# A change to a kernel

A Trainium2 kernel in raw Bass. Each change is traced through the code before it is run; then its result is given, and at the end why.

## The inputs

From the reference program:

~~~python
D_MODEL = 1024
BATCH = 1
SEQ = 512
DEPTH = 1
MEM_LEN = 256
RET_HEADS = 4
RET_HEAD_DIM = 128
RET_WIDTH = RET_HEADS * RET_HEAD_DIM
DIFF_HEADS = 4
DIFF_HALF_DIM = 64
DIFF_V_DIM = 2 * DIFF_HALF_DIM
DIFF_WIDTH = DIFF_HEADS * DIFF_V_DIM
MIX_WIDTH = RET_WIDTH + DIFF_WIDTH
IN_COLS = 4 * RET_WIDTH + 3 * DIFF_WIDTH
MEM_HEADS = 4
MEM_HEAD_DIM = D_MODEL // MEM_HEADS
D_FF = 2816
CHUNK = 128
Q_BLOCK = 128
EPS = 1e-6
NEG_BIG = -1e30
NEG_INF = -1e30
BIG = 1e30
NSA_HEADS = 16
NSA_GROUPS = 4
NSA_HPG = NSA_HEADS // NSA_GROUPS
NSA_DH = 64
NSA_SCALE = NSA_DH ** -0.5
CMP_BLOCK = 32
CMP_STRIDE = 16
CMP_HIDDEN = 128
SEL_BLOCK = 64
SEL_TOPK = 16
N_LOCAL_FORCED = 2
WINDOW = 512
SEL_QBLOCK = 32
WIN_QBLOCK = 128
ML_HEADS = 4
ML_DH = 128
ML_CHUNK = 64
CONV_WIDTH = 4
MEM_DH = 128
MEM_SCALE = MEM_DH ** -0.5
D_FF_2 = -(-8 * D_MODEL // (3 * 256)) * 256
N_BRANCH = 3
NSA_Q = NSA_HEADS * NSA_DH
NSA_KV = NSA_GROUPS * NSA_DH
ML_W = ML_HEADS * ML_DH
def setup_inputs(seed=0):
    out = dict(first_inputs(seed))
    for name, value in second_inputs(seed + 1).items():
        if name != "x":
            out[name + "_2"] = value
    return out
def setup_inputs(seed=0):
    import zlib
    import numpy as np
    out = dict(_drawn_inputs(seed))
    spreads = {}
    factors = {'norm_ffn1': 3.304,
     'ret_norm': 5.545,
     'diff_q_norm': 4.184,
     'diff_k_norm': 4.155,
     'diff_norm': 3.497,
     'norm_mem_q': 8.0,
     'norm_mem_kv': 8.0,
     'mem_q_norm': 8.0,
     'mem_k_norm': 8.0,
     'norm_ffn2': 6.054,
     'cmp_pe_k_2': 64.0,
     'ml_conv_b_2': 28.545,
     'g_mem_2': 5.377,
     'cmp_w1_k_2': 5.018,
     'cmp_w2_k_2': 5.064,
     'cmp_pe_v_2': 8.0,
     'ml_head_g_2': 8.0}
    for name, (base, spread) in spreads.items():
        noise = np.random.default_rng([zlib.crc32(name.encode()), seed]).standard_normal(out[name].shape)
        drawn = base * np.exp(spread * noise) if base else spread * noise
        out[name] = __import__('jax').numpy.asarray(drawn.astype(out[name].dtype))
    for name, factor in factors.items():
        out[name] = (out[name] * factor).astype(out[name].dtype)
    return out
~~~

## The kernel

This version passes the check below. Parts that the changes do not touch are left out, as marked.

~~~python
from contextlib import ExitStack, contextmanager
import numpy as np
import concourse.bass as bass
from concourse import mybir
F32 = mybir.dt.float32
ACT = mybir.ActivationFunctionType
ALU = mybir.AluOpType
AX = mybir.AxisListType
P = 128
D = 1024
T = 512
M = 256
KD = D // P
TT = T // P
MT = M // P
FF = 2816
KF = FF // P
KH = KF // 2
EPS = 1e-6
NEG = -1e30
HEADS = 4
CMP_L, CMP_S, CMP_N = 32, 16, 31
GROUPS = 4
LAM_INIT = 0.2
SLOTS = 6
G_FFN1, G_MIX, G_MEMQ, G_MEMKV, G_FFN2, G_OUT, G_PRE2, G_MEM2, G_POST2, G_PREF2, G_POSTF2 = range(0, 88, 8)
C_RET, C_DQ, C_DK, C_DN = 88, 89, 90, 91
C_MQ, C_MK = 92, 94
C_LAM = 96
C_HEAD = 100
C_HEADN = 11
C_GATEB = C_HEAD + HEADS * C_HEADN
C_PE = C_GATEB + 8
NPAR = C_PE + CMP_L
K_ID, K_ONE, K_BLK = 0, 128, 256
K_BASE = 384
K_CAUS = 0
K_CAUST = 512
K_CUM = 1024
K_CADD = 1536
K_CMUL = K_CADD + TT * CMP_N
K_SEL = K_CMUL + TT * CMP_N
NTAB = K_SEL + HEADS * P
NORM = dict(stats=1, free3=1, rcp=1, rinv=1, hs=KD)
SQUARES = dict(squares=KD, sums=KD, cleared=1)
CLEAR = dict(cleared=1)
RESCALE = dict(stats=1, free3=1, rcp=1, rinv=1, xs=KD, squares=KD, sums=KD, cleared=1)
FFN_UP = dict(products=4, free0=2, free1=2)
FFN_DOWN = dict(products=4, xs=2, squares=2, sums=2)
FFN_DOWN_Z = dict(products=4, free0=1, free1=1, squares=2, sums=2)
OUT_X = dict(products=4, xs=4, squares=4, sums=4)
OUT_Z = dict(products=4, free0=2, free1=2, squares=4, sums=4)
ADD_Z = dict(stats=1, free3=1, rcp=1, rinv=1, dve=KD, xs=KD, squares=KD, sums=KD, cleared=1)
ADD_Z_LAST = dict(stats=1, free3=1, rcp=1, rinv=1, dve=KD, xs=KD)
MEM_NORM = dict(stats=1, free3=1, rcp=1, rinv=1, mems=1)
RET = dict(products=4, free0=2, free1=1, free2=1, strips=1, scores=4, free4=2, free5=2, outs=1, free7=1,
           stats=2, free3=2, sqs=1, rcp=1, rinv=1, dve=1, cats=1)
LAM = dict(stats=1, free3=1, dve=3)
DIFF = dict(products=3, free0=1, free1=1, free2=1, strips=1, stats=3, free3=3, sqs=3, rcp=3, rinv=3,
            scores=8, free4=4, free5=4, negmax=8, exps=8, dve=16, probs=4, turned=4, free6=4,
            outs=1, free7=1, cats=1)
MEM1 = dict(products=6, free0=2, free1=2, free2=1, stats=2, free3=2, sqs=2, rcp=2, rinv=2, qks=4,
            scores=4, free4=2, free5=2, negmax=4, exps=4, dve=4, probs=4, turned=4, free6=4,
            outs=2, free7=2)
NJ = 32
NSA_PRE = dict(stats=1, free3=1, turned=1, free6=1)
NSA = dict(products=5, free0=2, free1=2, free2=1, heads=1, twins=1, stats=2, free3=2,
           scores=8 + NJ, free4=4 + NJ // 2, free5=4 + NJ // 2, cmps=4, negmax=NJ, exps=4 + NJ,
           dve=20 + NJ, probs=4 + NJ, turned=2 + 4 + NJ, free6=2 + 4 + NJ, outs=2, free7=2)
GATES = dict(gates=1, acts=5, free2=1, dve=4, stats=2, free3=2, turned=1, free6=1)
SPREAD = dict(scores=8, free4=4, free5=4)
ML = dict(products=4, free0=2, free1=1, free2=1, heads=1, dve=15, convs=2, exps=4, scores=4, free4=2,
          free5=2, outs=1, turned=1, free6=1, free7=1, sqs=1, stats=1, free3=1, rcp=1, rinv=1, cats=1)
MEM2 = dict(products=3, free0=1, free1=1, free2=1, scores=4, free4=2, free5=2, negmax=4, exps=4,
            dve=4, probs=4, turned=4, free6=4, outs=1, free7=1)
MERGE = dict(products=6, free0=3, free1=3, dve=2)
STREAM = [
# ... lines 78 to 86 left out
    def __init__(self):
        self.base = {**{f"free{b}": 1 for b in range(8)}, "cats": 1, "xs": 1}
        self.turn, self.events = None, {}
    def at(self, name, more=0):
        value = self.base.get(name, 0) + more
        if self.turn is not None and self.events.get(name, 0):
            value = self.turn * self.events[name] + value
        return value
    def past(self, events, turns=1):
        for name, k in events.items():
            self.base[name] = self.base.get(name, 0) + k * turns
        for slot in range(SLOTS):
            if slot in range(events.get("products", 0)):
                self.base[f"loads{slot}"] = self.base.get(f"loads{slot}", 0) + turns
    @contextmanager
    def turns(self, engine, turns, events):
        with engine.Fori(0, turns) as i:
            self.turn = i
            self.events = {**events, **{f"loads{s}": 1 for s in range(events["products"])}}
            yield i
        self.turn, self.events = None, {}
        self.past(events, turns)
def build(nc, xT, memT, mem2T, par, con, tab, headtab, w8, w11, w4, gatew, cmpw1, cmpw2, outT):
    with ExitStack() as ctx:
        def sb(name, *shape):
            return ctx.enter_context(nc.sbuf_tensor(name, [P, *shape], F32))
        def sem(name):
            return ctx.enter_context(nc.semaphore(name))
        bank = [ctx.enter_context(nc.psum_tensor(f"bank{b}", [P, 512], F32)) for b in range(8)]
# ... lines 116 to 121 left out
        params = sb("params", NPAR)
# ... lines 123 to 127 left out
        sq = sb("sq", 2, T)
        sqh = sb("sqh", 2, T)
        var = sb("var", T)
        rc = sb("rc", T)
        rinv = sb("rinv", T)
        silu = sb("silu", 3, T)
        qs = sb("qs", 2, T)
        ks = sb("ks", 2, T)
        vs = sb("vs", T)
        PT = sb("PT", TT, T)
        sc = sb("sc", 2, T)
        ex = sb("ex", 3, T)
        strip = sb("strip", T)
        lanes = sb("lanes", 64)
# ... lines 142 to 153 left out
        o_sb = sb("o_sb", 2, T)
# ... lines 155 to 164 left out
        le = lanes[:, 16:18]
        lprod = lanes[:, 18:20]
        maxs = lanes[:, 20:22]
        cmx, csum, cgate = lanes[:, 24:28], lanes[:, 28:32], lanes[:, 32:36]
        x_loaded = sem("x_loaded")
        params_loaded = sem("params_loaded")
        consts_loaded = sem("consts_loaded")
# ... lines 172 to 175 left out
        strips = sem("head_strip_loaded")
        twins = sem("key_twins_copied")
        stored = sem("stored")
        free = [sem(f"bank{b}_free") for b in range(8)]
        products = sem("panel_products")
        stats = sem("sums_over_partitions")
        scores = sem("scores_made")
        turned = sem("probs_turned")
        outs = sem("attention_out")
        gates_made = sem("gates_made")
        rcp = sem("reciprocal_mean_square")
        hs = sem("h_tiles")
        xs = sem("x_tiles")
        negmaxs = sem("negated_maxima")
        probs = sem("probabilities")
        cmps = sem("shifted_compressed_scores")
        cats = sem("head_outputs")
        mems = sem("memory_normed")
        qks = sem("queries_keys_normed")
        dves = sem("vector_steps")
        rinvs = sem("inverse_rms")
        squares = sem("squares")
        sqs = sem("head_squares")
# ... lines 199 to 201 left out
        sums = sem("square_sums")
        cleared = sem("sum_cleared")
        heads = sem("head_tables")
        zeros_set = sem("zeros_set")
        block = ctx.enter_context(nc.Block())
        @block.sync
        def _(sp):
            n = Counts()
            panel = {8: 0, KH: 0, 4: 0}
            source = {8: w8, KH: w11, 4: w4}
            before = 4
            for phase, (turns, events, ktiles) in enumerate(STREAM):
                c = len(ktiles)
                per = {k: ktiles.count(k) for k in set(ktiles)}
                first = 0
                if phase == 0:
                    for j in range(c):
                        sp.dma_start(slot[j][:, 0:8, :], w8[j]).then_inc(loaded[j], 16)
                    n.past(events)
                    panel[8] += c
                    first = 1
                with n.turns(sp, turns - first, events) as i:
                    for j, k in enumerate(ktiles):
                        sp.wait_ge(products, n.at("products", j + 1 - min(c, before)))
                        at = panel[k] + ktiles[:j].count(k) + i * per[k]
                        src = source[k][bass.ds(at, 1)].rearrange("a p k c -> p (a k) c")
                        sp.dma_start(slot[j][:, 0:k, :], src).then_inc(loaded[j], 16)
                for k in per:
                    panel[k] += per[k] * (turns - first)
                before = c
            n.past(ADD_Z_LAST)
            done = TOTAL["xs"] - KD
            for k in range(KD):
                sp.wait_ge(xs, done + k + 1)
                sp.dma_start(outT[k], x[:, k, :]).then_inc(stored, 16)
            sp.wait_ge(stored, 16 * KD)
        @block.gpsimd
        def _(pool):
            n = Counts()
            for z in (pc[:, :, :], hidv[:, :, :], vb[:, :, :], xp[:, :, 0:3]):
                last = pool.memset(z, 0.0)
            last.then_inc(zeros_set, 1)
            def clear_sum(stat):
                pool.wait_ge(stats, n.at("stats", stat))
                pool.memset(ssum[:, :], 0.0).then_inc(cleared, 1)
            def add_square(k, parity, width=T):
                pool.wait_ge(squares, n.at("squares", k + 1))
                pool.wait_ge(sums, n.at("sums", k))
                pool.tensor_tensor(ssum[:, 0:width], ssum[:, 0:width], sq[:, parity, 0:width],
                                   ALU.add).then_inc(sums, 1)
            def sum_tiles(stat, width=T):
                clear_sum(stat)
                pool.wait_ge(cleared, n.at("cleared", 1))
                for k in range(KD):
                    add_square(k, k % 2, width)
            def sum_in_turns(turns, events, per):
                with n.turns(pool, turns, events):
                    for k in range(per):
                        add_square(k, k % 2)
            def cleared_before_turns():
                clear_sum(0)
                n.past(CLEAR)
                pool.wait_ge(cleared, n.at("cleared"))
            def ffn(down, per):
                n.past(FFN_UP, KF // 2)
                cleared_before_turns()
                sum_in_turns(4, down, per)
# ... lines 269 to 314 left out
        def _(pe):
            n = Counts()
            def panel(j, out, moving, stationary_tokens=False, k0=0, ks_=KD, start=True, stop=True, ready=None):
                pe.wait_ge(loaded[j], 16 * n.at(f"loads{j}", 1))
                if stationary_tokens:
                    for t in range(moving.shape[2] // P):
                        for k in range(ks_):
                            mm = pe.matmul(out(t), moving[:, k, t * P:(t + 1) * P], slot[j][:, k, :],
                                           start=(k == 0), stop=(k == ks_ - 1))
                else:
                    for k in range(ks_):
                        if ready is not None:
                            pe.wait_ge(hs, ready - KD + k + 1)
                        mm = pe.matmul(out, slot[j][:, k, :], moving[:, k0 + k, :],
                                       start=(start and k == 0), stop=(stop and k == ks_ - 1))
                mm.then_inc(products, 1)
            def emptied(b, more=0):
                pe.wait_ge(free[b], n.at(f"free{b}", more))
            def stat(k, matrix, *sources):
                emptied(3, k)
                width = sources[0].shape[1]
                for a, s in enumerate(sources):
                    mm = pe.matmul(bank[3][:, 0:width], matrix, s, start=(a == 0),
                                   stop=(a == len(sources) - 1))
                mm.then_inc(stats, 1)
            def norm(width=T):
                pe.wait_ge(sums, n.at("sums"))
                stat(0, ones, ssum[:, 0:width])
# ... lines 343 to 359 left out
            def out_product(events, moving, ready_sem, ready):
                with n.turns(pe, 2, events):
                    for j in range(4):
                        if "xs" in events:
                            pe.wait_ge(xs, n.at("xs", j - 1))
                        else:
                            emptied(j % 2, j // 2)
                        pe.wait_ge(ready_sem, ready)
                        panel(j, bank[j % 2][:, :], moving)
            def scores_of(k, lhs, rhs, width):
                b = 4 + k % 2
                emptied(b, k // 2)
                for a in range(len(lhs)):
                    mm = pe.matmul(bank[b][:, 0:width], lhs[a], rhs[a], start=(a == 0), stop=(a == len(lhs) - 1))
                mm.then_inc(scores, 1)
            def turn_probs(k, tile, source, p):
                pe.wait_ge(probs, n.at("probs", p))
                emptied(6, k)
                for b in range(tile):
                    mm = pe.transpose(bank[6][:, b * P:(b + 1) * P], source[:, b * P:(b + 1) * P], ident)
                mm.then_inc(turned, 1)
            def causal_out(out, values, start=True):
                for j in range(TT):
                    mm = pe.matmul(out[:, j * P:T], values(j), PT[:, j, j * P:T], start=(start and j == 0),
                                   stop=(start and j == TT - 1), skip_group_check=not start)
                return mm
# ... lines 386 to 455 left out
            with n.turns(pe, HEADS, MEM1):
# ... lines 457 to 467 left out
                emptied(2)
                for c in range(2):
                    panel(4 + c, lambda t: bank[2][:, t * M + c * P:t * M + (c + 1) * P], memh, True)
                pe.wait_ge(qks, n.at("qks", 4))
                emptied(2, 1)
                for s in range(TT + 2):
                    if s < TT:
# ... lines 475 to 671 left out
        def _(act):
# ... lines 673 to 680 left out
            act.dma_start(w2[:, :], cmpw2).then_inc(cmp_loaded, 16)
            def square(k, parity, source, first=False):
                if not (first and k < 2):
                    act.wait_ge(sums, n.at("sums", k - 1))
                act.activation(sq[:, parity, 0:source.shape[1]], source, ACT.Square).then_inc(squares, 1)
            def root(k):
                act.wait_ge(rcp, n.at("rcp", k + 1))
                act.activation(rinv[:, :], rc[:, :], ACT.Sqrt).then_inc(rinvs, 1)
            def head_square(k, half, source, read):
                act.wait_ge(stats, n.at("stats", read))
                act.activation(sqh[:, half, 0:source.shape[1]], source, ACT.Square).then_inc(sqs, 1)
            def copy(out, source, b, scale=1.0):
                act.activation(out, source, ACT.Copy, scale=scale).then_inc(free[b], 1)
            def x_squares(turns, events, per):
                with n.turns(act, turns, events) as i:
                    for k in range(per):
                        act.wait_ge(xs, n.at("xs", k + 1))
                        square(k, k % 2, x[:, bass.ds(i * per + k, 1), :].rearrange("p a t -> p (a t)"))
            def z_squares(turns, events, per, z, panels_each):
                with n.turns(act, turns, events) as i:
                    for k in range(per):
                        b = k % 2
                        act.wait_ge(products, n.at("products", panels_each * (k + 1)))
                        square(k, k % 2, bank[b][:, :])
                        copy(z[:, bass.ds(i * per + k, 1), :].rearrange("p a t -> p (a t)"), bank[b][:, :], b)
            def norm():
                root(0)
                n.past(NORM)
            def ffn_up():
                with n.turns(act, KF // 2, FFN_UP):
                    for u in range(2):
                        act.wait_ge(products, n.at("products", 2 * u + 1))
                        act.wait_ge(free[1], n.at("free1", u - 1) if u else n.at("free1"))
                        act.activation(silu[:, u, :], bank[0][:, :], ACT.Silu).then_inc(free[0], 1)
            def ffn():
                ffn_up()
                n.past(CLEAR)
                x_squares(4, FFN_DOWN, 2)
                norm()
            def exponential(k, width):
                act.wait_ge(negmaxs, n.at("negmax", k + 1))
                act.activation(ex[:, k % 3, 0:width], sc[:, k % 2, 0:width], ACT.Exp, bias=negmax[:, k % 2:k % 2 + 1],
                               accum_out=esum[:, k % 3:k % 3 + 1]).then_inc(exps, 1)
            def place_turned(k, i, blocks):
                act.wait_ge(turned, n.at("turned", k + 1))
                copy(PT[:, 0:blocks, i * P:(i + 1) * P],
                     bank[6][:, 0:blocks * P].rearrange("p (a b) -> p a b", a=blocks), 6)
            act.wait_ge(x_loaded, 16)
            for k in range(KD):
                square(k, k % 2, x[:, k, :], first=True)
            n.past(SQUARES)
            norm()
# ... lines 733 to 737 left out
            def load_strip(i):
                act.wait_ge(cats, n.at("cats"))
                act.dma_start(strip[:, :], headtab[bass.ds(i, 1)].rearrange("a p t -> p (a t)")).then_inc(strips, 16)
            with n.turns(act, HEADS, RET) as i:
# ... lines 742 to 748 left out
                act.activation(silu[:, 0, :], bank[0][:, :], ACT.Silu).then_inc(free[0], 1)
                act.wait_ge(outs, n.at("outs", 1))
                copy(o_sb[:, 0, :], bank[7][:, :], 7)
                act.wait_ge(free[3], n.at("free3", 1))
                head_square(0, 0, o_sb[:, 1, :], 1)
                root(0)
            act.wait_ge(stats, n.at("stats", 1))
            act.activation(le, bank[3][:, 0:2], ACT.Exp).then_inc(free[3], 1)
            n.past(LAM)
            root(0)
            n.past(MEM_NORM)
            with n.turns(act, HEADS, DIFF) as i:
                load_strip(i + HEADS)
                for c in range(2):
                    act.wait_ge(products, n.at("products", c + 1))
                    head_square(c, c, bank[c][:, :], 0)
                root(0)
                root(1)
                act.wait_ge(products, n.at("products", 3))
                copy(vs[:, :], bank[2][:, :], 2)
                for s in range(8 + 4):
                    if s < 8:
                        exponential(s, (s // 2 + 1) * P)
                    if s >= 4 and s % 2 == 1:
                        i = (s - 4) // 2
                        place_turned(i, i, i + 1)
                act.wait_ge(outs, n.at("outs", 1))
                head_square(2, 0, bank[7][:, :], 2)
                root(2)
            n.past(CLEAR)
            x_squares(2, OUT_X, 4)
            norm()
            with n.turns(act, HEADS, MEM1) as i:
                for c in range(2):
                    act.wait_ge(products, n.at("products", c + 1))
                    act.wait_ge(stats, n.at("stats"))
                    mm = act.activation(sqh[:, c, :], bank[c][:, :], ACT.Square)
                mm.then_inc(sqs, 1)
                root(0)
                for c in range(2):
                    act.wait_ge(products, n.at("products", c + 3))
                    act.wait_ge(stats, n.at("stats", 1))
                    mm = act.activation(sqh[:, c, 0:M], bank[c][:, 0:M], ACT.Square)
                mm.then_inc(sqs, 1)
                root(1)
                act.wait_ge(products, n.at("products", 6))
                copy(vs[:, :], bank[2][:, :], 2)
                for s in range(TT + 2):
# ... lines 797 to 807 left out
            ffn_up()
            n.past(CLEAR)
            x_squares(4, FFN_DOWN, 2)
            root(0)
            for k in range(KD):
                act.wait_ge(xs, n.at("xs", k + 1))
                square(k, k % 2, x[:, k, :])
            n.past(RESCALE)
# ... lines 816 to 839 left out
            with n.turns(act, GROUPS, NSA) as i:
# ... lines 841 to 870 left out
                for s in range(NJ + 2):
# ... lines 872 to 879 left out
                    if s >= 3 and (s - 3) % 16 == 15:
                        pair = (s - 3) // 16
                        act.wait_ge(outs, n.at("outs", pair + 1))
                        copy(hid[:, bass.ds(i * 2 + pair, 1), :].rearrange("p a t -> p (a t)"), bank[7][:, :], 7)
                act.wait_ge(outs, n.at("outs", 2))
                copy(hid[:, bass.ds(i * 2 + 1, 1), :].rearrange("p a t -> p (a t)"), bank[7][:, :], 7)
            root(0)
            n.past(MEM_NORM)
            for s in range(8):
                act.wait_ge(scores, n.at("scores", s + 1))
# ... lines 890 to 892 left out
            with n.turns(act, HEADS, ML):
# ... lines 894 to 905 left out
                for j in range(TT):
                    act.wait_ge(dves, n.at("dve", 9 + j))
                    act.activation(hid[:, 18 + j, 0:T - j * P], hid[:, 18 + j, 0:T - j * P], ACT.Exp).then_inc(exps, 1)
                act.wait_ge(turned, n.at("turned", 1))
                act.activation(var[:, :], bank[6][:, :], ACT.Abs).then_inc(free[6], 1)
                act.wait_ge(free[7], n.at("free7", 1))
                head_square(0, 0, o_sb[:, 0, :], 0)
                root(0)
            with n.turns(act, HEADS, MEM2) as i:
                act.wait_ge(products, n.at("products", 1))
                copy(qs[:, 0, :], bank[0][:, :], 0, P ** -0.5)
# ... lines 917 to 927 left out
            with n.turns(act, KD, MERGE):
                for j in range(3):
                    act.wait_ge(products, n.at("products", 2 * j + 1))
                    act.wait_ge(free[1], n.at("free1", j) if j < 1 else n.at("free1", j - 1))
                    act.activation(silu[:, j, :], bank[0][:, :], ACT.Sigmoid).then_inc(free[0], 1)
            n.past(CLEAR)
            z_squares(2, OUT_Z, 4, hid, 1)
            root(0)
            for k in range(KD):
                act.wait_ge(xs, n.at("xs", k + 1))
                square(k, k % 2, x[:, k, :])
            n.past(ADD_Z)
            norm()
            ffn_up()
            n.past(CLEAR)
            z_squares(4, FFN_DOWN_Z, 2, big8, 2)
            root(0)
            n.past(ADD_Z_LAST)
        @block.vector
        def _(dve):
            n = Counts()
            def reciprocal_mean(k, r, scale, eps, width=T):
                dve.wait_ge(stats, n.at("stats", k + 1))
                dve.tensor_scalar(var[:, 0:width], bank[3][:, 0:width], scale, eps, ALU.mult, ALU.add).then_inc(free[3], 1)
                dve.wait_ge(free[3], n.at("free3", k + 1))
                dve.reciprocal(rc[:, 0:width], var[:, 0:width]).then_inc(rcp, 1)
                dve.wait_ge(rinvs, n.at("rinv", r + 1))
            def scaled(out, source, gain, width=T):
                return dve.scalar_tensor_tensor(out, source, gain, rinv[:, 0:width], ALU.mult, ALU.mult)
            def apply_norm(g):
                for k in range(KD):
                    scaled(h[:, k, :], x[:, k, :], params[:, g + k:g + k + 1]).then_inc(hs, 1)
            def norm(g):
                reciprocal_mean(0, 0, 1.0 / D, EPS)
                apply_norm(g)
                n.past(NORM)
            def tile(a, k):
                return a[:, bass.ds(k, 1), :].rearrange("p a t -> p (a t)")
            def ffn_up():
                with n.turns(dve, KF // 2, FFN_UP) as i:
                    for u in range(2):
                        dve.wait_ge(free[0], n.at("free0", u + 1))
                        dve.wait_ge(products, n.at("products", 2 * u + 2))
                        dve.tensor_tensor(tile(hid, i * 2 + u), silu[:, u, :], bank[1][:, :],
                                          ALU.mult).then_inc(free[1], 1)
            def ffn_down():
                n.past(CLEAR)
                with n.turns(dve, 4, FFN_DOWN) as i:
                    for u in range(2):
                        dve.wait_ge(products, n.at("products", 2 * u + 2))
                        dve.scalar_tensor_tensor(tile(x, i * 2 + u), bank[u][:, :], 0.5, tile(x, i * 2 + u),
                                                 ALU.mult, ALU.add).then_inc(xs, 1)
            def out_x():
                n.past(CLEAR)
                with n.turns(dve, 2, OUT_X) as i:
                    for k in range(4):
                        dve.wait_ge(products, n.at("products", k + 1))
                        dve.tensor_tensor(tile(x, i * 4 + k), bank[k % 2][:, :], tile(x, i * 4 + k),
                                          ALU.add).then_inc(xs, 1)
            def masked_scores(k, width, mask, b_more=0, s_more=0):
                b = 4 + k % 2
                dve.wait_ge(scores, n.at("scores", s_more + k + 1))
                dve.memset(lanes[:, 42:43], 0.0)
                dve.tensor_tensor_reduce(sc[:, k % 2, 0:width], bank[b][:, 0:width], mask, 1.0, -3e38,
                                         ALU.add, ALU.max, maxs[:, k % 2:k % 2 + 1]).then_inc(free[b], 1)
                dve.wait_ge(free[b], n.at(f"free{b}", b_more + k // 2 + 1))
                dve.tensor_scalar(negmax[:, k % 2:k % 2 + 1], maxs[:, k % 2:k % 2 + 1], -1.0, None,
                                  ALU.mult).then_inc(negmaxs, 1)
            def normalise(k, width, gate=None, d_more=0, e_more=0):
                dve.wait_ge(exps, n.at("exps", e_more + k + 1))
                dve.reciprocal(rsm[:, k % 3:k % 3 + 1], esum[:, k % 3:k % 3 + 1]).then_inc(dves, 1)
                dve.wait_ge(dves, n.at("dve", d_more + k + 1))
                e = ex[:, k % 3, 0:width]
                if gate is None:
                    dve.tensor_scalar(e, e, rsm[:, k % 3:k % 3 + 1], None, ALU.mult).then_inc(probs, 1)
                else:
                    dve.tensor_scalar(e, e, rsm[:, k % 3:k % 3 + 1], gate, ALU.mult, ALU.mult).then_inc(probs, 1)
# ... lines 1005 to 1015 left out
            with n.turns(dve, HEADS, RET) as i:
# ... lines 1017 to 1024 left out
                dve.wait_ge(stats, n.at("stats", 1))
                dve.wait_ge(free[7], n.at("free7", 1))
                dve.scalar_tensor_tensor(o_sb[:, 1, :], bank[3][:, :], -1.0 / P, o_sb[:, 0, :],
                                         ALU.mult, ALU.add).then_inc(free[3], 1)
                reciprocal_mean(1, 0, 1.0 / P, EPS)
                scaled(o_sb[:, 1, :], o_sb[:, 1, :], params[:, C_RET:C_RET + 1]).then_inc(dves, 1)
                dve.wait_ge(dves, n.at("dve", 1))
                dve.wait_ge(free[0], n.at("free0", 2))
                dve.tensor_tensor(tile(hid, i), o_sb[:, 1, :], silu[:, 0, :], ALU.mult).then_inc(cats, 1)
            dve.tensor_tensor(lprod[0:64, :], params[0:64, C_LAM:C_LAM + 2], params[0:64, C_LAM + 2:C_LAM + 4],
                              ALU.mult).then_inc(dves, 1)
            dve.tensor_scalar(dn_gain, params[:, C_DN:C_DN + 1], 1.0 - LAM_INIT, None, ALU.mult).then_inc(dves, 1)
            dve.wait_ge(free[3], n.at("free3", 1))
            dve.tensor_scalar(nlam, le[:, 1:2], le[:, 0:1], -LAM_INIT, ALU.subtract, ALU.add).then_inc(dves, 1)
            n.past(LAM)
            dve.wait_ge(dves, n.at("dve"))
            def norm_memory(g):
                reciprocal_mean(0, 0, 1.0 / D, EPS, M)
                for k in range(KD):
                    last = scaled(memh[:, k, :], memh[:, k, :], params[:, g + k:g + k + 1], M)
                last.then_inc(mems, 1)
                n.past(MEM_NORM)
            norm_memory(G_MEMKV)
            with n.turns(dve, HEADS, DIFF) as i:
                reciprocal_mean(0, 0, 1.0, 64 * EPS)
                scaled(qs[:, 0, :], bank[0][:, :], params[:, C_DQ:C_DQ + 1]).then_inc(free[0], 1)
                reciprocal_mean(1, 1, 1.0 / 64, EPS)
                scaled(ks[:, 0, :], bank[1][:, :], params[:, C_DK:C_DK + 1]).then_inc(free[1], 1)
                dve.wait_ge(strips, 16 * n.at("strips", 1))
                for s in range(8 + 1):
                    if s < 8:
                        width = (s // 2 + 1) * P
                        masked_scores(s, width, strip[:, T - width:T])
                    if s >= 1:
# ... lines 1059 to 1066 left out
                        else:
                            dve.tensor_scalar(r, r, nlam, None, ALU.mult).then_inc(dves, 1)
                            dve.wait_ge(dves, n.at("dve", 2 * a + 2))
                            dve.scalar_tensor_tensor(o_sb[:, row % 2, 0:width], e, r, ex[:, (a - 1) % 3, 0:width],
                                                     ALU.mult, ALU.add).then_inc(probs, 1)
                reciprocal_mean(2, 2, 1.0 / P, EPS)
                scaled(tile(hid, i + HEADS), bank[7][:, :], dn_gain).then_inc(free[7], 1)
                dve.wait_ge(free[7], n.at("free7", 1))
                dve.tensor_copy(lanes[:, 40:41], lanes[:, 8:9]).then_inc(cats, 1)
            out_x()
            norm(G_MEMQ)
            with n.turns(dve, HEADS, MEM1):
                reciprocal_mean(0, 0, 1.0, M * EPS)
                for c in range(2):
                    dve.wait_ge(sqs, n.at("sqs", 1))
                    scaled(qs[:, c, :], bank[c][:, :], params[:, C_MQ + c:C_MQ + c + 1]).then_inc(free[c], 1)
                dve.tensor_copy(lanes[:, 41:42], lanes[:, 8:9]).then_inc(qks, 2)
                reciprocal_mean(1, 1, 1.0 / M, EPS, M)
                for c in range(2):
                    scaled(ks[:, c, 0:M], bank[c][:, 0:M], params[:, C_MK + c:C_MK + c + 1], M).then_inc(free[c], 1)
                dve.tensor_copy(lanes[:, 41:42], lanes[:, 8:9]).then_inc(qks, 2)
                for s in range(TT + 1):
                    if s < TT:
                        masked_scores(s, M, no_mask)
# ... lines 1091 to 1093 left out
            norm(G_FFN2)
            ffn_up()
            ffn_down()
            reciprocal_mean(0, 0, 1.0 / D, EPS)
            for k in range(KD):
                scaled(x[:, k, :], x[:, k, :], params[:, G_OUT + k:G_OUT + k + 1]).then_inc(xs, 1)
            n.past(RESCALE)
            norm(G_PRE2)
# ... lines 1102 to 1173 left out
            with n.turns(dve, HEADS, ML) as i:
# ... lines 1175 to 1190 left out
                for j in range(TT):
# ... lines 1192 to 1194 left out
                    dve.scalar_tensor_tensor(PT[:, j, j * P:T], bank[b][:, 0:w], P ** -0.5, hid[:, 18 + j, 0:w],
                                             ALU.mult, ALU.mult).then_inc(free[b], 1)
                dve.wait_ge(free[6], n.at("free6", 1))
                dve.tensor_tensor(var[:, :], var[:, :], tile(emb, i), ALU.max).then_inc(dves, 1)
                dve.wait_ge(dves, n.at("dve", 13))
                dve.reciprocal(rc[:, :], var[:, :]).then_inc(dves, 1)
                dve.wait_ge(dves, n.at("dve", 14))
                dve.wait_ge(outs, n.at("outs", 1))
                dve.tensor_tensor(o_sb[:, 0, :], bank[7][:, :], rc[:, :], ALU.mult).then_inc(free[7], 1)
                reciprocal_mean(0, 0, 1.0 / P, EPS)
                scaled(o_sb[:, 1, :], o_sb[:, 0, :], hp[:, 10:11]).then_inc(dves, 1)
                dve.wait_ge(dves, n.at("dve", 15))
                dve.wait_ge(free[0], n.at("free0", 2))
                dve.tensor_tensor(tile(hid, i + 8), o_sb[:, 1, :], silu[:, 0, :], ALU.mult).then_inc(cats, 1)
            with n.turns(dve, HEADS, MEM2):
# ... lines 1210 to 1214 left out
            with n.turns(dve, KD, MERGE) as i:
# ... lines 1216 to 1223 left out
                dve.wait_ge(dves, n.at("dve", 1))
                dve.tensor_tensor(tile(big8, i), sc[:, 0, :], ex[:, 2, :], ALU.add).then_inc(dves, 1)
            def add_z(z, g, events):
                reciprocal_mean(0, 0, 1.0 / D, EPS)
                for k in range(KD + 1):
                    if k < KD:
                        scaled(z[:, k, :], z[:, k, :], params[:, g + k:g + k + 1]).then_inc(dves, 1)
                    if k >= 1:
                        dve.wait_ge(dves, n.at("dve", k))
                        dve.tensor_tensor(x[:, k - 1, :], x[:, k - 1, :], z[:, k - 1, :], ALU.add).then_inc(xs, 1)
                n.past(events)
# ... lines 1235 to 1242 left out
TOTAL = {"xs": 1 + 2 * 8 + 2 * 8 + 8 + 8 + 8}
def _panels(np_, w, cols, k0=0, k1=None):
    w = w[k0:k1]
    a = w.reshape(w.shape[0] // P, P, w.shape[1])
    return [np_.ascontiguousarray(a[:, :, c].transpose(1, 0, 2)) for c in cols]
# ... lines 1248 to 1272 left out
def kernel(**inputs):
# ... lines 1274 to 1277 left out
    I = {k: _np.asarray(v) for k, v in inputs.items()}
    def W(name):
        return I[name][0]
    def cols(start, width=P):
        return slice(start, start + width)
    def two(a, b, width=64):
        return _np.r_[a:a + width, b:b + width]
    w8, w11, w4 = [], [], []
    def ffn(w1, w3, w2, off3=0):
        for f in range(KF):
            w8.extend(_panels(_np, w1, [cols(f * P)]))
            w8.extend(_panels(_np, w3, [cols(off3 + f * P)]))
        for m in range(KD):
            for half in range(2):
                w11.extend(_panels(_np, w2, [cols(m * P)], half * KH * P, (half + 1) * KH * P))
# ... lines 1293 to 1307 left out
        def kv(b):
            return kv0 + b * 256 + g * 64
# ... lines 1310 to 1359 left out
    args = [nc.dram_tensor(k, a.shape, _mybir.dt.from_np(a.dtype), kind="ExternalInput").ap() for k, a in arrays.items()]
    args.append(nc.dram_tensor("outT", (KD, P, T), _mybir.dt.float32, kind="ExternalOutput").ap())
# ... lines 1362 to 1365 left out
~~~

## The check

Each version is built for the chip and then run in the instruction-level simulator with its race detector on. The run must end, and the outputs must be finite and agree with the reference within bounds. A version can fail by a data race, a semaphore race, a deadlock, NaN or inf, wrong values, a read of memory that it has not written, or a refusal by the build. The simulator fills memory that was never written with NaN and refuses most reads of bytes that still belong to an earlier tile.

## Change 1, to the kernel above

~~~diff
--- before.py
+++ after.py
@@ -41,25 +41,25 @@
 K_CMUL = K_CADD + TT * CMP_N
 K_SEL = K_CMUL + TT * CMP_N
 NTAB = K_SEL + HEADS * P
-NORM = dict(stats=1, free3=1, rcp=1, rinv=1, hs=KD)
+NORM = dict(stats=1, free3=1, rinv=1, hs=KD)
 SQUARES = dict(squares=KD, sums=KD, cleared=1)
 CLEAR = dict(cleared=1)
-RESCALE = dict(stats=1, free3=1, rcp=1, rinv=1, xs=KD, squares=KD, sums=KD, cleared=1)
+RESCALE = dict(stats=1, free3=1, rinv=1, xs=KD, squares=KD, sums=KD, cleared=1)
 FFN_UP = dict(products=4, free0=2, free1=2)
 FFN_DOWN = dict(products=4, xs=2, squares=2, sums=2)
 FFN_DOWN_Z = dict(products=4, free0=1, free1=1, squares=2, sums=2)
 OUT_X = dict(products=4, xs=4, squares=4, sums=4)
 OUT_Z = dict(products=4, free0=2, free1=2, squares=4, sums=4)
-ADD_Z = dict(stats=1, free3=1, rcp=1, rinv=1, dve=KD, xs=KD, squares=KD, sums=KD, cleared=1)
-ADD_Z_LAST = dict(stats=1, free3=1, rcp=1, rinv=1, dve=KD, xs=KD)
-MEM_NORM = dict(stats=1, free3=1, rcp=1, rinv=1, mems=1)
+ADD_Z = dict(stats=1, free3=1, rinv=1, dve=KD, xs=KD, squares=KD, sums=KD, cleared=1)
+ADD_Z_LAST = dict(stats=1, free3=1, rinv=1, dve=KD, xs=KD)
+MEM_NORM = dict(stats=1, free3=1, rinv=1, mems=1)
 RET = dict(products=4, free0=2, free1=1, free2=1, strips=1, scores=4, free4=2, free5=2, outs=1, free7=1,
-           stats=2, free3=2, sqs=1, rcp=1, rinv=1, dve=1, cats=1)
+           stats=2, free3=2, sqs=1, rinv=1, dve=1, cats=1)
 LAM = dict(stats=1, free3=1, dve=3)
-DIFF = dict(products=3, free0=1, free1=1, free2=1, strips=1, stats=3, free3=3, sqs=3, rcp=3, rinv=3,
+DIFF = dict(products=3, free0=1, free1=1, free2=1, strips=1, stats=3, free3=3, sqs=3, rinv=3,
             scores=8, free4=4, free5=4, negmax=8, exps=8, dve=16, probs=4, turned=4, free6=4,
             outs=1, free7=1, cats=1)
-MEM1 = dict(products=6, free0=2, free1=2, free2=1, stats=2, free3=2, sqs=2, rcp=2, rinv=2, qks=4,
+MEM1 = dict(products=6, free0=2, free1=2, free2=1, stats=2, free3=2, sqs=2, rinv=2, qks=4,
             scores=4, free4=2, free5=2, negmax=4, exps=4, dve=4, probs=4, turned=4, free6=4,
             outs=2, free7=2)
 NJ = 32
@@ -70,7 +70,7 @@
 GATES = dict(gates=1, acts=5, free2=1, dve=4, stats=2, free3=2, turned=1, free6=1)
 SPREAD = dict(scores=8, free4=4, free5=4)
 ML = dict(products=4, free0=2, free1=1, free2=1, heads=1, dve=15, convs=2, exps=4, scores=4, free4=2,
-          free5=2, outs=1, turned=1, free6=1, free7=1, sqs=1, stats=1, free3=1, rcp=1, rinv=1, cats=1)
+          free5=2, outs=1, turned=1, free6=1, free7=1, sqs=1, stats=1, free3=1, rinv=1, cats=1)
 MEM2 = dict(products=3, free0=1, free1=1, free2=1, scores=4, free4=2, free5=2, negmax=4, exps=4,
             dve=4, probs=4, turned=4, free6=4, outs=1, free7=1)
 MERGE = dict(products=6, free0=3, free1=3, dve=2)
@@ -128,8 +128,7 @@
         sq = sb("sq", 2, T)
         sqh = sb("sqh", 2, T)
         var = sb("var", T)
-        rc = sb("rc", T)
-        rinv = sb("rinv", T)
+        rinv = sb("rinv", 2, T)
         silu = sb("silu", 3, T)
         qs = sb("qs", 2, T)
         ks = sb("ks", 2, T)
@@ -165,6 +164,7 @@
         le = lanes[:, 16:18]
         lprod = lanes[:, 18:20]
         maxs = lanes[:, 20:22]
+        eps_1, eps_64, eps_m = lanes[:, 48:49], lanes[:, 49:50], lanes[:, 50:51]
         cmx, csum, cgate = lanes[:, 24:28], lanes[:, 28:32], lanes[:, 32:36]
         x_loaded = sem("x_loaded")
         params_loaded = sem("params_loaded")
@@ -183,7 +183,6 @@
         turned = sem("probs_turned")
         outs = sem("attention_out")
         gates_made = sem("gates_made")
-        rcp = sem("reciprocal_mean_square")
         hs = sem("h_tiles")
         xs = sem("x_tiles")
         negmaxs = sem("negated_maxima")
@@ -240,6 +239,8 @@
             n = Counts()
             for z in (pc[:, :, :], hidv[:, :, :], vb[:, :, :], xp[:, :, 0:3]):
                 last = pool.memset(z, 0.0)
+            for e, value in ((eps_1, EPS), (eps_64, 64 * EPS), (eps_m, M * EPS)):
+                last = pool.memset(e, value)
             last.then_inc(zeros_set, 1)
             def clear_sum(stat):
                 pool.wait_ge(stats, n.at("stats", stat))
@@ -683,9 +684,13 @@
                 if not (first and k < 2):
                     act.wait_ge(sums, n.at("sums", k - 1))
                 act.activation(sq[:, parity, 0:source.shape[1]], source, ACT.Square).then_inc(squares, 1)
-            def root(k):
-                act.wait_ge(rcp, n.at("rcp", k + 1))
-                act.activation(rinv[:, :], rc[:, :], ACT.Sqrt).then_inc(rinvs, 1)
+            def root(k, stat, scale, eps, width=T):
+                if k:
+                    act.wait_ge(rinvs, n.at("rinv", k))
+                act.wait_ge(stats, n.at("stats", stat + 1))
+                act.activation(var[:, 0:width], bank[3][:, 0:width], ACT.Ln, scale=scale, bias=eps).then_inc(free[3], 1)
+                act.wait_ge(free[3], n.at("free3", stat + 1))
+                act.activation(rinv[:, k % 2, 0:width], var[:, 0:width], ACT.Exp, scale=-0.5).then_inc(rinvs, 1)
             def head_square(k, half, source, read):
                 act.wait_ge(stats, n.at("stats", read))
                 act.activation(sqh[:, half, 0:source.shape[1]], source, ACT.Square).then_inc(sqs, 1)
@@ -704,7 +709,7 @@
                         square(k, k % 2, bank[b][:, :])
                         copy(z[:, bass.ds(i * per + k, 1), :].rearrange("p a t -> p (a t)"), bank[b][:, :], b)
             def norm():
-                root(0)
+                root(0, 0, 1.0 / D, eps_1)
                 n.past(NORM)
             def ffn_up():
                 with n.turns(act, KF // 2, FFN_UP):
@@ -726,6 +731,7 @@
                 copy(PT[:, 0:blocks, i * P:(i + 1) * P],
                      bank[6][:, 0:blocks * P].rearrange("p (a b) -> p a b", a=blocks), 6)
             act.wait_ge(x_loaded, 16)
+            act.wait_ge(zeros_set, 1)
             for k in range(KD):
                 square(k, k % 2, x[:, k, :], first=True)
             n.past(SQUARES)
@@ -751,19 +757,20 @@
                 copy(o_sb[:, 0, :], bank[7][:, :], 7)
                 act.wait_ge(free[3], n.at("free3", 1))
                 head_square(0, 0, o_sb[:, 1, :], 1)
-                root(0)
+                root(0, 1, 1.0 / P, eps_1)
             act.wait_ge(stats, n.at("stats", 1))
             act.activation(le, bank[3][:, 0:2], ACT.Exp).then_inc(free[3], 1)
             n.past(LAM)
-            root(0)
+            root(0, 0, 1.0 / D, eps_1, M)
             n.past(MEM_NORM)
+            act.wait_ge(mems, n.at("mems"))
             with n.turns(act, HEADS, DIFF) as i:
                 load_strip(i + HEADS)
                 for c in range(2):
                     act.wait_ge(products, n.at("products", c + 1))
                     head_square(c, c, bank[c][:, :], 0)
-                root(0)
-                root(1)
+                root(0, 0, 1.0, eps_64)
+                root(1, 1, 1.0 / 64, eps_1)
                 act.wait_ge(products, n.at("products", 3))
                 copy(vs[:, :], bank[2][:, :], 2)
                 for s in range(8 + 4):
@@ -774,7 +781,7 @@
                         place_turned(i, i, i + 1)
                 act.wait_ge(outs, n.at("outs", 1))
                 head_square(2, 0, bank[7][:, :], 2)
-                root(2)
+                root(2, 2, 1.0 / P, eps_1)
             n.past(CLEAR)
             x_squares(2, OUT_X, 4)
             norm()
@@ -784,13 +791,13 @@
                     act.wait_ge(stats, n.at("stats"))
                     mm = act.activation(sqh[:, c, :], bank[c][:, :], ACT.Square)
                 mm.then_inc(sqs, 1)
-                root(0)
+                root(0, 0, 1.0, eps_m)
                 for c in range(2):
                     act.wait_ge(products, n.at("products", c + 3))
                     act.wait_ge(stats, n.at("stats", 1))
                     mm = act.activation(sqh[:, c, 0:M], bank[c][:, 0:M], ACT.Square)
                 mm.then_inc(sqs, 1)
-                root(1)
+                root(1, 1, 1.0 / M, eps_1, M)
                 act.wait_ge(products, n.at("products", 6))
                 copy(vs[:, :], bank[2][:, :], 2)
                 for s in range(TT + 2):
@@ -808,7 +815,7 @@
             ffn_up()
             n.past(CLEAR)
             x_squares(4, FFN_DOWN, 2)
-            root(0)
+            root(0, 0, 1.0 / D, eps_1)
             for k in range(KD):
                 act.wait_ge(xs, n.at("xs", k + 1))
                 square(k, k % 2, x[:, k, :])
@@ -883,7 +890,7 @@
                         copy(hid[:, bass.ds(i * 2 + pair, 1), :].rearrange("p a t -> p (a t)"), bank[7][:, :], 7)
                 act.wait_ge(outs, n.at("outs", 2))
                 copy(hid[:, bass.ds(i * 2 + 1, 1), :].rearrange("p a t -> p (a t)"), bank[7][:, :], 7)
-            root(0)
+            root(0, 0, 1.0 / D, eps_1, M)
             n.past(MEM_NORM)
             for s in range(8):
                 act.wait_ge(scores, n.at("scores", s + 1))
@@ -910,7 +917,7 @@
                 act.activation(var[:, :], bank[6][:, :], ACT.Abs).then_inc(free[6], 1)
                 act.wait_ge(free[7], n.at("free7", 1))
                 head_square(0, 0, o_sb[:, 0, :], 0)
-                root(0)
+                root(0, 0, 1.0 / P, eps_1)
             with n.turns(act, HEADS, MEM2) as i:
                 act.wait_ge(products, n.at("products", 1))
                 copy(qs[:, 0, :], bank[0][:, :], 0, P ** -0.5)
@@ -932,7 +939,7 @@
                     act.activation(silu[:, j, :], bank[0][:, :], ACT.Sigmoid).then_inc(free[0], 1)
             n.past(CLEAR)
             z_squares(2, OUT_Z, 4, hid, 1)
-            root(0)
+            root(0, 0, 1.0 / D, eps_1)
             for k in range(KD):
                 act.wait_ge(xs, n.at("xs", k + 1))
                 square(k, k % 2, x[:, k, :])
@@ -941,24 +948,20 @@
             ffn_up()
             n.past(CLEAR)
             z_squares(4, FFN_DOWN_Z, 2, big8, 2)
-            root(0)
+            root(0, 0, 1.0 / D, eps_1)
             n.past(ADD_Z_LAST)
         @block.vector
         def _(dve):
             n = Counts()
-            def reciprocal_mean(k, r, scale, eps, width=T):
-                dve.wait_ge(stats, n.at("stats", k + 1))
-                dve.tensor_scalar(var[:, 0:width], bank[3][:, 0:width], scale, eps, ALU.mult, ALU.add).then_inc(free[3], 1)
-                dve.wait_ge(free[3], n.at("free3", k + 1))
-                dve.reciprocal(rc[:, 0:width], var[:, 0:width]).then_inc(rcp, 1)
+            def inverse_rms(r=0):
                 dve.wait_ge(rinvs, n.at("rinv", r + 1))
-            def scaled(out, source, gain, width=T):
-                return dve.scalar_tensor_tensor(out, source, gain, rinv[:, 0:width], ALU.mult, ALU.mult)
+            def scaled(out, source, gain, width=T, r=0):
+                return dve.scalar_tensor_tensor(out, source, gain, rinv[:, r % 2, 0:width], ALU.mult, ALU.mult)
             def apply_norm(g):
                 for k in range(KD):
                     scaled(h[:, k, :], x[:, k, :], params[:, g + k:g + k + 1]).then_inc(hs, 1)
             def norm(g):
-                reciprocal_mean(0, 0, 1.0 / D, EPS)
+                inverse_rms()
                 apply_norm(g)
                 n.past(NORM)
             def tile(a, k):
@@ -1026,7 +1029,7 @@
                 dve.wait_ge(free[7], n.at("free7", 1))
                 dve.scalar_tensor_tensor(o_sb[:, 1, :], bank[3][:, :], -1.0 / P, o_sb[:, 0, :],
                                          ALU.mult, ALU.add).then_inc(free[3], 1)
-                reciprocal_mean(1, 0, 1.0 / P, EPS)
+                inverse_rms()
                 scaled(o_sb[:, 1, :], o_sb[:, 1, :], params[:, C_RET:C_RET + 1]).then_inc(dves, 1)
                 dve.wait_ge(dves, n.at("dve", 1))
                 dve.wait_ge(free[0], n.at("free0", 2))
@@ -1039,17 +1042,17 @@
             n.past(LAM)
             dve.wait_ge(dves, n.at("dve"))
             def norm_memory(g):
-                reciprocal_mean(0, 0, 1.0 / D, EPS, M)
+                inverse_rms()
                 for k in range(KD):
                     last = scaled(memh[:, k, :], memh[:, k, :], params[:, g + k:g + k + 1], M)
                 last.then_inc(mems, 1)
                 n.past(MEM_NORM)
             norm_memory(G_MEMKV)
             with n.turns(dve, HEADS, DIFF) as i:
-                reciprocal_mean(0, 0, 1.0, 64 * EPS)
+                inverse_rms()
                 scaled(qs[:, 0, :], bank[0][:, :], params[:, C_DQ:C_DQ + 1]).then_inc(free[0], 1)
-                reciprocal_mean(1, 1, 1.0 / 64, EPS)
-                scaled(ks[:, 0, :], bank[1][:, :], params[:, C_DK:C_DK + 1]).then_inc(free[1], 1)
+                inverse_rms(1)
+                scaled(ks[:, 0, :], bank[1][:, :], params[:, C_DK:C_DK + 1], r=1).then_inc(free[1], 1)
                 dve.wait_ge(strips, 16 * n.at("strips", 1))
                 for s in range(8 + 1):
                     if s < 8:
@@ -1069,21 +1072,21 @@
                             dve.wait_ge(dves, n.at("dve", 2 * a + 2))
                             dve.scalar_tensor_tensor(o_sb[:, row % 2, 0:width], e, r, ex[:, (a - 1) % 3, 0:width],
                                                      ALU.mult, ALU.add).then_inc(probs, 1)
-                reciprocal_mean(2, 2, 1.0 / P, EPS)
+                inverse_rms(2)
                 scaled(tile(hid, i + HEADS), bank[7][:, :], dn_gain).then_inc(free[7], 1)
                 dve.wait_ge(free[7], n.at("free7", 1))
                 dve.tensor_copy(lanes[:, 40:41], lanes[:, 8:9]).then_inc(cats, 1)
             out_x()
             norm(G_MEMQ)
             with n.turns(dve, HEADS, MEM1):
-                reciprocal_mean(0, 0, 1.0, M * EPS)
+                inverse_rms()
                 for c in range(2):
                     dve.wait_ge(sqs, n.at("sqs", 1))
                     scaled(qs[:, c, :], bank[c][:, :], params[:, C_MQ + c:C_MQ + c + 1]).then_inc(free[c], 1)
                 dve.tensor_copy(lanes[:, 41:42], lanes[:, 8:9]).then_inc(qks, 2)
-                reciprocal_mean(1, 1, 1.0 / M, EPS, M)
+                inverse_rms(1)
                 for c in range(2):
-                    scaled(ks[:, c, 0:M], bank[c][:, 0:M], params[:, C_MK + c:C_MK + c + 1], M).then_inc(free[c], 1)
+                    scaled(ks[:, c, 0:M], bank[c][:, 0:M], params[:, C_MK + c:C_MK + c + 1], M, r=1).then_inc(free[c], 1)
                 dve.tensor_copy(lanes[:, 41:42], lanes[:, 8:9]).then_inc(qks, 2)
                 for s in range(TT + 1):
                     if s < TT:
@@ -1094,7 +1097,7 @@
             norm(G_FFN2)
             ffn_up()
             ffn_down()
-            reciprocal_mean(0, 0, 1.0 / D, EPS)
+            inverse_rms()
             for k in range(KD):
                 scaled(x[:, k, :], x[:, k, :], params[:, G_OUT + k:G_OUT + k + 1]).then_inc(xs, 1)
             n.past(RESCALE)
@@ -1197,11 +1200,11 @@
                 dve.wait_ge(free[6], n.at("free6", 1))
                 dve.tensor_tensor(var[:, :], var[:, :], tile(emb, i), ALU.max).then_inc(dves, 1)
                 dve.wait_ge(dves, n.at("dve", 13))
-                dve.reciprocal(rc[:, :], var[:, :]).then_inc(dves, 1)
+                dve.reciprocal(ex[:, 0, :], var[:, :]).then_inc(dves, 1)
                 dve.wait_ge(dves, n.at("dve", 14))
                 dve.wait_ge(outs, n.at("outs", 1))
-                dve.tensor_tensor(o_sb[:, 0, :], bank[7][:, :], rc[:, :], ALU.mult).then_inc(free[7], 1)
-                reciprocal_mean(0, 0, 1.0 / P, EPS)
+                dve.tensor_tensor(o_sb[:, 0, :], bank[7][:, :], ex[:, 0, :], ALU.mult).then_inc(free[7], 1)
+                inverse_rms()
                 scaled(o_sb[:, 1, :], o_sb[:, 0, :], hp[:, 10:11]).then_inc(dves, 1)
                 dve.wait_ge(dves, n.at("dve", 15))
                 dve.wait_ge(free[0], n.at("free0", 2))
@@ -1224,7 +1227,7 @@
                 dve.wait_ge(dves, n.at("dve", 1))
                 dve.tensor_tensor(tile(big8, i), sc[:, 0, :], ex[:, 2, :], ALU.add).then_inc(dves, 1)
             def add_z(z, g, events):
-                reciprocal_mean(0, 0, 1.0 / D, EPS)
+                inverse_rms()
                 for k in range(KD + 1):
                     if k < KD:
                         scaled(z[:, k, :], z[:, k, :], params[:, g + k:g + k + 1]).then_inc(dves, 1)
~~~

### Trace

1. The diff, in order.
   - Event dicts: `rcp` leaves NORM, RESCALE, ADD_Z, ADD_Z_LAST, MEM_NORM, RET, DIFF, MEM1 and ML. `rinv` counts stay.
   - SBUF: `rc` goes; `rinv` becomes `[P, 2, T]`. `eps_1, eps_64, eps_m` are lanes 48, 49 and 50.
   - The semaphore `rcp` goes.
   - Pool: three memsets join the group whose last one increments `zeros_set`.
   - ACT `root`: Ln of bank 3 into `var` (inc `free[3]`), then Exp into `rinv[k % 2]` (inc `rinvs`).
   - ACT waits for `zeros_set` at the start, and for `mems` before DIFF.
   - Every `root` call gets a stat index, scale, eps and width.
   - DVE: `reciprocal_mean` becomes `inverse_rms` (one wait on `rinvs`); `scaled` takes `r`.
   - ML: the reciprocal goes to `ex[:, 0, :]`.

2. Arithmetic. Before: sqrt(1/(scale·s+eps)). Now: exp(-0.5·ln(scale·s+eps)), the same function. The pairs match call by call: RET stat 1 has 1/P; DIFF has 1 with 64·EPS, 1/64 with EPS, 1/P with EPS; MEM1 has 1 with M·EPS and 1/M with EPS; norms have 1/D. s is a sum of squares, so the Ln argument is at least EPS and no NaN follows. With |ln| near 14 to 20, fp32 rounding costs about 1e-6 relative, and the exp error of 165 ULP in the Trainium skill's "ScalarE: Activation LUTs" is about 2e-5. Small.

3. Operands. ACT may read PSUM, and `bias` is a `[P,1]` fp32 AP as in `exponential`. Space: `rc` and `rinv` took 2·T floats; the new `rinv` takes 2·T. No growth.

4. Who writes the eps lanes first? Pool does, and `last.then_inc(zeros_set, 1)` now sits on the eps_m memset. Each Q7 core takes its share in order, and completion needs all eight, so the earlier memsets are covered. ACT waits for `zeros_set` before any root. Printed lanes are 8, 16 to 21, 24 to 35 and 40 to 42, so 48 to 50 are free among them; lines 155 to 164 are left out and may name more.

5. Counts. `free3` starts at base 1. The first norm waits `stats` 1, Ln raises free3 to 2, and the wait `n.at("free3", 1)` is 2. RET turn i: DVE makes the first increment (stat 0), PE's `emptied(3, 1)` waits for it, stat 1 follows, ACT waits `stats` +2, Ln makes the second, and the wait is +2, matching `free3=2`. DIFF: roots 0, 1, 2 with `rinv=3`; root(1) waits for rinv +1, root(2) for +2. MEM1: 2. Each free3 increment follows a PE stat which waited for the previous one, so two engines incrementing it stay in sequence. `stats` gets no new increment.

6. Does Ln to Exp through `var`, and Exp to DVE, hold? The free3 wait orders the former, `rinvs` the latter. Is the next Ln ahead of the previous Exp's read of `var`? Root(1) and root(2) wait for `rinvs`; a root(0) comes behind DVE work that waited on `rinvs`.

7. The main question: `rcp` used to put every DVE read of `rinv` before the next Exp. Is each overwrite still ordered?
   - norm, then FFN: the eight `hs` increments precede the products, so they precede xs, squares and the next stat. Ordered.
   - RET turn 0: its products need all `hs`. Turns 1 to 3: `load_strip` waits `cats`, incremented after the `scaled` of the turn before. Ordered.
   - RET turn 3 to MEM_NORM: DVE waits `dves` after `scaled`, then increments `cats` and makes `lprod`; ACT waits for the LAM stat, which comes from that product. Ordered.
   - MEM_NORM to DIFF turn 0: DIFF products use `h`, not `memh`, so the stat could arrive while DVE still scales `memh`. The added `act.wait_ge(mems, n.at("mems"))` equals 1 and is raised by the last `scaled`. Closed.
   - DIFF root(2) overwrites half 0, read by `scaled(qs...)`. ACT has by then done eight `exponential`, each behind a `negmaxs` that DVE issues after it. Closed. Root(0) of the next turn follows `load_strip`'s `cats`, which follows `scaled(tile(hid...))`. Root(1) overwrites half 1, read a whole turn earlier.
   - MEM1: root(0) overwrites half 0, root(1) half 1. The readers increment `free[c]`, and ACT passes `negmaxs` waits between turns. Closed.

8. Later roots. RESCALE: norm's stat needs eight squares, each behind `xs` k+1, so all eight `scaled` are done. Second MEM_NORM: the previous readers are the `hs` of G_PRE2; NSA products follow. ML turn 0 after it has no `mems` wait, but ACT waits `free[7]` first, raised by a DVE instruction behind `norm_memory` in the in-order DVE stream. ML turns 1 to 3: the same `free[7]`. OUT_Z: ML's last `scaled` lies behind `cats` and MERGE. ADD_Z to norm: eight `xs`, each behind its `dves` step. ADD_Z_LAST: the `hs` precede ffn_up. All ordered.

9. `var` has changed owner. In ML, DVE writes and reads it; the reciprocal is waited on (`dve` 14) before the product that raises `free[7]`, and ACT's square, the stat and Ln follow. Abs of the next turn comes behind ACT's wait on `cats`, which DVE raises after its wait on `rinvs`. Other uses in lines 1102 to 1173 are not printed.

10. `ex[:, 0, :]` in ML: DVE writes it and reads it after `dve` 14. MEM2's `exponential(0)` overwrites it; ACT passed `free[7]` of the last turn, raised by the reading instruction. Earlier readers, NSA's transposes and DVE, precede ML's `free[6]`. Use inside 894 to 905 or 1175 to 1190 is left out.

11. PSUM conflicts. Bank 3: ACT reads only after `stats`, and PE writes after `free[3]`. RET's DVE read of bank 3 ends before stat 1. Banks 0 and 1 in DIFF: ACT's squares precede root(0), so DVE reads bank 0 afterwards; meanwhile ACT is in banks 3 and 2. Bank 7: `head_square(2)` precedes its stat, so DVE reads the bank afterwards. In MEM1, ACT's second square of bank 0 needs products 3, behind DVE's `free[0]`, and DVE is then in bank 1. DVE's dropped `stats` wait is carried by `rinvs`, since ACT waited for the stat.

12. Deadlock: the roots lose a DVE step. The new waits outside `root` are `zeros_set`, raised by Pool unconditionally, and `mems`, raised by DVE after `rinvs`, which ACT issued earlier. No cycle.

13. No fault was found in the printed lines. The riskiest access is DIFF's first Exp into `rinv[:, 0, :]` while `norm_memory` reads it; `act.wait_ge(mems, n.at("mems"))` closes it. What remains is unprinted uses of lanes 48 to 50, `var` and `ex`. The forecast is a pass.

Verdict before the run: it passes the check (chance of passing: 85 in 100).

### Result

The version failed with a data race.

~~~text
RaceCondition: Single-core race (core 0)
WRITE(lanes) without proper synchronization with prior op WRITE(lanes) which is DVE instruction #332, but this WRITE is only synchronized with DVE instructions through #331.
Prior Instruction I-5414 : DVE TensorCopy out=[dt.float32@lanes_set+41:[[64, 128], [1, 1]]] in=[dt.float32@lanes_set+8:[[64, 128], [1, 1]]]  update:S[queries_keys_normed]+=2
Current Instruction I-5420 : DVE TensorCopy out=[dt.float32@lanes_set+41:[[64, 128], [1, 1]]] in=[dt.float32@lanes_set+8:[[64, 128], [1, 1]]]  update:S[queries_keys_normed]+=2
~~~

## Trying a fix

Both operations are MEM1's `dve.tensor_copy(lanes[:, 41:42], lanes[:, 8:9]).then_inc(qks, 2)`: I-5414 is the first, I-5420 the second. The second is synchronized only through DVE #331, one short of the first, #332. #331 is `scaled(qs[:, c, :], ...)` at c=1. Its `free[1]` lets PE make the key product, from which ACT's squares, the stat, `rinvs` and `inverse_rms(1)` follow. Nothing in that chain waits for `qks`. The removed `reciprocal_mean(1, 1, 1.0 / M, EPS, M)` had a DVE instruction behind #332 increment `free[3]`, and DVE waited on it, which covered #332. Replacing that line by `inverse_rms(1)` set the fault off. A repair can make DVE wait for the first copy; a `qks` wait directly before the second names that copy. At the other printed `inverse_rms` calls ACT's chain already covers the earlier DVE results that DVE rewrites or reads next.

~~~diff
--- before.py
+++ after.py
@@ -1088,4 +1088,5 @@
                 for c in range(2):
                     scaled(ks[:, c, 0:M], bank[c][:, 0:M], params[:, C_MK + c:C_MK + c + 1], M, r=1).then_inc(free[c], 1)
+                dve.wait_ge(qks, n.at("qks", 2))
                 dve.tensor_copy(lanes[:, 41:42], lanes[:, 8:9]).then_inc(qks, 2)
                 for s in range(TT + 1):
~~~

The first copy raises `qks` by 2 in each turn and MEM1 counts 4, so the wait for `n.at("qks", 2)` is met by exactly that copy, and the second increment comes after the wait on the same engine. No deadlock or semaphore race follows, and no space is used. The next turn's first copy is ordered through PE's wait for 4 and the scores. What remains is a later fault hidden behind this one, likely in the left-out uses of `ex` or `var`. Chance of passing: 83 in 100.

The patched version passed the check.

The run confirms that a wait on the first copy's own `qks` increment closes the reported race and that no second one was hidden; the patched version was not run on a chip. It cures the race and keeps the whole change, giving up only DVE's freedom to issue the second copy before the first completes. A separate lane for the second copy would also end the overlap, untried. The PE waits in the cause's chain, and the scores order in the forecast, were guesses at left-out lines.

## Why change 1 failed

The rule that decides the case comes from the message: a DVE write over an earlier DVE write needs a synchronised order, and queue order is not enough.

Likely only the checker objects: both copies take lane 8, no printed line reads lane 41, and the Trainium skill's "PSUM — Partial Sum Buffer" calls VectorE's queue strict FIFO. Not run on a chip.

The trace in hindsight. No step visited the `qks` copies. Step 7 reduced the removed block to one job, that "`rcp` used to put every DVE read of `rinv` before the next Exp". Step 11 then accounted for just one removed DVE wait: "DVE's dropped `stats` wait is carried by `rinvs`". The other removed wait, `dve.wait_ge(free[3], n.at("free3", k + 1))`, was never followed as DVE waiting on its own recent work.

Step 7's MEM1 line checked `rinv` halves and closed with "The readers increment `free[c]`". It did not check the other DVE outputs. The two writes to `lanes[:, 41:42]` are printed, with `inverse_rms(1)` and two `scaled` calls between them. Asking which wait proves the first copy complete before the second gives none: the printed wait on `qks` is PE's, and its target of 4 needs both copies.

Step 13's "No fault was found in the printed lines" therefore missed one that they show. Its remaining worry, unprinted uses of lanes 48 to 50, `var` and `ex`, pointed elsewhere; the patched version passed with those lines untouched.

To carry over. When a change moves work off DVE and removes a wait on DVE's own increment, list every DVE write issued before that wait and rewritten or read by DVE after it, and every DVE read issued before it whose bytes DVE rewrites after it, dummy signalling copies included, and find a remaining wait or an explicit drain that covers each one.
